# A change to a kernel

A Trainium2 kernel in raw Bass. Each change is traced through the code before it is run; then its result is given, and at the end why.

## The inputs

From the reference program:

~~~python
D_MODEL = 1024
BATCH = 1
SEQ = 256
DEPTH = 2
N_MIXERS = 2
CONV_WIDTH = 31
SSM_GROUP = 16
SSM_GROUPS = D_MODEL // SSM_GROUP
SSM_STATE = 64
DT_MIN = 1e-3
DT_MAX = 1e-1
D_FF_DENSE = 2816
N_EXPERTS = 8
TOP_K = 2
D_FF_EXPERT = 3584
NORM_EPS = 1e-6
N_CONV_LAYERS = (DEPTH + 1) // 2
N_SSM_LAYERS = DEPTH // 2
kernel_name = "hybrid_conformer_s5_moe_adaln"
F32 = jnp.float32
~~~

The reference program's inputs, by name, type and shape:

~~~text
x: float32 [1, 256, 1024]
c: float32 [1, 1024]
mod_w: float32 [2, 1024, 6144]
mod_b: float32 [2, 6144]
norm1_g: float32 [2, 1024]
norm2_g: float32 [2, 1024]
conv_w_pw1: float32 [1, 1024, 2048]
conv_b_pw1: float32 [1, 2048]
conv_w_dw: float32 [1, 31, 1024]
conv_b_dw: float32 [1, 1024]
conv_ln_g: float32 [1, 1024]
conv_ln_b: float32 [1, 1024]
conv_w_pw2: float32 [1, 1024, 1024]
conv_b_pw2: float32 [1, 1024]
ssm_a_re: float32 [1, 64, 64]
ssm_a_im: float32 [1, 64, 64]
ssm_log_dt: float32 [1, 64]
ssm_b_re: float32 [1, 64, 64, 16]
ssm_b_im: float32 [1, 64, 64, 16]
ssm_c_re: float32 [1, 64, 16, 64]
ssm_c_im: float32 [1, 64, 16, 64]
ssm_d: float32 [1, 1024]
ssm_w_glu: float32 [1, 1024, 2048]
ssm_b_glu: float32 [1, 2048]
ffn_w_gate: float32 [1, 1024, 2816]
ffn_w_up: float32 [1, 1024, 2816]
ffn_w_down: float32 [1, 2816, 1024]
moe_w_router: float32 [1, 1024, 8]
moe_b_router: float32 [1, 8]
moe_w_gate: float32 [1, 8, 1024, 3584]
moe_w_up: float32 [1, 8, 1024, 3584]
moe_w_down: float32 [1, 8, 3584, 1024]
final_norm_g: float32 [1024]
~~~

## The kernel

This version passes the check below. Parts that the changes do not touch are left out, as marked.

~~~python
from contextlib import ExitStack
import numpy as np
import concourse.bass as bass
from concourse import mybir
F32 = mybir.dt.float32
F32R = mybir.dt.float32r
I32 = mybir.dt.int32
ACT = mybir.ActivationFunctionType
ALU = mybir.AluOpType
AX = mybir.AxisListType
P = 128
D, T, DEPTH = 1024, 256, 2
KC = D // P
TB = T // P
# ... lines 15 to 23 stand in the diff
EARLY_SLOTS = 4
# ... lines 25 to 27 left out
CONV_MODS, NORM_MODS, FFN_MODS, S5_MODS = 2, 4, 6, 8
FFN_MOD_BLOCKS = (2, 4, 6, 8)
def early_stream():
# ... lines 31 to 35 left out
    late = mods[2 * FFN_MODS:2 * S5_MODS]
# ... lines 37 to 46 left out
    tiles += [("glu", q) for q in range(4)]
# ... lines 48 to 71 left out
UNITS = split_units()
UNIT = {x: n for n, x in enumerate(UNITS)}
# ... lines 74 to 91 left out
HW = 2048
# ... lines 93 to 107 left out
ROWS = {}
# ... lines 109 to 120 left out
def trunk(nc, x, c, mod_w, mod_b, norm1_g, norm2_g, w_pw1, b_pw1, w_dw, b_dw, ln_g, ln_b, w_pw2,
# ... lines 122 to 124 left out
    with ctx:
        BASE = 16512
        def at(name, shape, offset, dtype=F32):
            return nc.alloc_sbuf_tensor_at(name, shape, dtype, offset=BASE + offset)
        def sem(name):
            return ctx.enter_context(nc.semaphore(name))
        KB = 1024
# ... lines 132 to 134 left out
        LOW = 80 * KB
        bbT = [at(f"bbT_{n}", [P, KC, P], LOW + 4 * KB * n) for n, _ in enumerate("ri")]
        cT = [at(f"cT_{n}", [P, KC, P], LOW + 8 * KB + 4 * KB * n) for n, _ in enumerate("ri")]
        modacc = at("modacc", [P, 2, 512], LOW + 16 * KB)
        diag = at("diag", [P, 2, PE_TAPS, P], LOW + 24 * KB)
        tapped = at("tapped", [P, TAP_RING, T], LOW + 20 * KB)
        tapsum = at("tapsum", [P, 2, T], LOW + 28 * KB)
# ... lines 142 to 151 stand in the diff
        upad = at("upad", [P, KC, PAD], B + 8 * KB)
        conv = at("conv", [P, KC, T], B + 17 * KB + 512)
        rows = at("rows", [P, len(ROW_TILES), P], B + 26 * KB)
        braw = [at(f"braw_{n}", [P, TILES, GC], B + 29 * KB + 2 * KB * n) for n in range(2)]
        bblk = [at(f"bblk_{n}", [P, TILES, 2 * GC], B + 33 * KB + 4 * KB * n) for n in range(2)]
# ... lines 157 to 166 stand in the diff
        sq_late = at("sq_late", [P, KC, T], B + 40 * KB)
        y_tok = at("y_tok", [P, TB, D], B + 48 * KB)
        g2_row = at("g2_row", [P, D], B + 56 * KB)
        y_exp = at("y_exp", [P, D], B + 60 * KB)
# ... lines 171 to 174 left out
        yT = at("yT", [P, KC, T], 184 * KB)
# ... lines 176 to 180 left out
        M = 192 * KB
        ident = at("ident", [P, P], M)
# ... lines 183 to 187 left out
        cond_late = at("cond_late", [P, KC, 32], M + 1024 + 512)
        zeros = at("zeros", [P, P], M + 1024 + 512)
        sum_col = at("sum_col", [P, 1], M + 4224)
        modraw = at("modraw", [P, DEPTH * 6, KC], M + 15616)
# ... lines 192 to 198 stand in the diff
        selT = at("selT", [P, T], M + 10048, F32R)
        yx_hi = at("yx_hi", [P, 512], M + 4256, F32R)
        tmp = at("tmp", [P, 2, 512], M + 11072)
# ... lines 202 to 227 left out
        psum = [ctx.enter_context(nc.psum_tensor(f"bank{n}", [P, 512], F32)) for n in range(8)]
        def col(name, i=0):
            tile, r, _ = ROWS[name]
            return cols[:, tile, r + i:r + i + 1]
        def colv(name, i, n):
            tile, r, _ = ROWS[name]
# ... lines 234 to 240 left out
        def unit_views(u):
# ... lines 242 to 251 left out
                w, lo = (t[:, :, k * 256:(k + 1) * 256].rearrange("p k (g n) -> p k g n", g=2) for t in (w, lo))
# ... lines 253 to 260 stand in the diff
        rows_t, cols_ready = sem("rows_t"), sem("cols_ready")
        cond_ready, sum_col_ready = sem("cond_ready"), sem("sum_col_ready")
        x_t, h_ready = sem("x_t"), sem("h_ready")
        mod_part, mod_acc, mod_sum, mod_raw, modc_ready = (
            sem(n) for n in ("mod_part", "mod_acc", "mod_sum", "mod_raw", "modc_ready"))
        ab_ready = sem("ab_ready")
        sq_ready, sum_ready, var_ready, std_ready = (sem(n) for n in ("sq_ready", "sum_ready", "var_ready", "std_ready"))
        raw_ready, y_ready = sem("raw_ready"), sem("y_ready")
# ... lines 269 to 276 left out
        tapped_ready, tapsum_ready = sem("tapped_ready"), sem("tapsum_ready")
        diag_made, taps_done = sem("diag_made"), sem("taps_done")
        chain, tap, rot = sem("chain"), sem("tap"), sem("rot")
        blk_ready, blk_t, blk_c = sem("blk_ready"), sem("blk_t"), sem("blk_c")
        trig_in, trig, trig_out = sem("trig_in"), sem("trig"), sem("trig_out")
# ... lines 282 to 291 stand in the diff
        tok_t, tok_c, exp2_in, exp2 = sem("tok_t"), sem("tok_c"), sem("exp2_in"), sem("exp2")
# ... lines 293 to 306 left out
        zeros_ready, now_ready, acc_half = sem("zeros_ready"), sem("now_ready"), sem("acc_half")
# ... lines 308 to 314 stand in the diff
            if m < 2 * S5_MODS:
                return psum[6], psum[7], tmp[:, :, T:2 * T]
            return psum[6], psum[7], modacc_s5[:, :].rearrange("p (a n) -> p a n", a=2)
        def mc(l, v, kc=None):
# ... lines 319 to 344 left out
        def load_rows(eng, names):
            for name in names:
                tile, r, k = ROWS[name]
                dst = ldt_rows[r:r + k, 0:2] if name == "log_dt" else rows[r:r + k, tile, :]
                eng.dma_start(dst, row_srcs[name]).then_inc(rows_in, 16)
        @block.sync
        def _(sp):
            sp.dma_start(x_tok[:, 0, :], x[0, 0:P, :]).then_inc(x_in, 16)
            load_rows(sp, ROW_NAMES[1::2])
            for n, (kind, i) in enumerate(STREAM):
# ... lines 355 to 363 stand in the diff
                a = arr[slot_of(n)]
                if kind == "mod":
                    (l, v), h = MOD_ORDER[i // 2], i % 2
                    src = mod_w[l, :, v * D + h * 512:v * D + (h + 1) * 512]
                    sp.dma_start(early(n, KC), src.rearrange("(k p) n -> p k n", p=P)).then_inc(a, 16)
                elif kind in ("pw1", "glu"):
                    w = w_pw1 if kind == "pw1" else w_glu
                    for g in range(2):
                        src = w[0, :, g * D + i * 256:g * D + (i + 1) * 256]
                        sp.dma_start(early(n, KC)[:, :, g * 256:(g + 1) * 256],
                                     src.rearrange("(k p) n -> p k n", p=P)).then_inc(a, 16)
                elif kind == "gu":
                    for g, w in enumerate((w_gate, w_up)):
                        src = w[0, :, i * 256:(i + 1) * 256]
                        sp.dma_start(early(n, KC)[:, :, g * 256:(g + 1) * 256],
                                     src.rearrange("(k p) n -> p k n", p=P)).then_inc(a, 16)
                elif kind == "pw2":
                    src = w_pw2[0, :, i * 512:(i + 1) * 512]
                    sp.dma_start(early(n, KC), src.rearrange("(k p) n -> p k n", p=P)).then_inc(a, 16)
                else:
                    src = w_down[0, i * 256:(i + 1) * 256, :]
# ... lines 385 to 415 left out
            sp.wait_ge(lo_ready, total * NH)
            sp.dma_start(fin_g[:, :], final_g.rearrange("(a n) -> a n", a=1).broadcast_to([P, D])).then_inc(fg_in, 16)
            for tb in range(TB):
                sp.wait_ge(fin_ready, tb + 1)
                sp.dma_start(out[0, tb * P:(tb + 1) * P, :], acc[:, tb, :]).then_inc(out_done, 16)
            sp.wait_ge(out_done, 16 * TB)
        @block.gpsimd
        def _(pool):
            pool.memset(ident[:, :], 0.0).then_inc(pool_own, 1)
            pool.memset(ones[:, :], 1.0).then_inc(consts, 1)
# ... lines 426 to 441 stand in the diff
                pool.wait_ge(tapped_ready, q + 1)
                o = tapsum[:, n % 2, :]
                if k > 1:
                    pool.wait_ge(tapsum_ready, tap_adds(q) - 1)
# ... lines 446 to 455 stand in the diff
                pool.wait_ge(pool_own, own)
                pool.tensor_scalar(tabs[:, n, :], tabs[:, n, :], MAGIC, None, ALU.subtract).then_inc(rnd_ready, 1)
                if n >= 2:
                    pool.wait_ge(sin_ready, n - 1)
                    pool.tensor_scalar(tabc[:, n - 2, :], tabc[:, n - 2, :], -2.0, 1.0,
                                       ALU.mult, ALU.add).then_inc(tab_ready, 1)
            for n in (TILES - 2, TILES - 1):
                pool.wait_ge(sin_ready, n + 1)
# ... lines 464 to 479 stand in the diff
            pool.wait_ge(pool_own, own + 1)
            pool.affine_select(out=tri[:, :], in_=tri[:, :], compare_op=ALU.is_ge, fill=0.0,
                               base=0, pattern=[[1, P]], channel_multiplier=-1).then_inc(consts, 1)
        @block.scalar
        def _(act):
            load_rows(act, ROW_NAMES[0::2])
            act.dma_start(x_tok[:, 1, :], x[0, P:2 * P, :]).then_inc(x_in, 16)
# ... lines 487 to 504 left out
            def split_hi(u):
                t = WHERE[UNITS[u][:2]]
                act.wait_ge(arr[slot_of(t)], arrived_count(t))
                if u >= 2:
                    name, count = unit_used(u - 2)
                    act.wait_ge(CONSUMED[name], count)
                w, _, hi = unit_views(u)
                act.activation(hi, w, ACT.Copy).then_inc(ehi_ready, 1)
            def y_split_hi(dst, g, ready, count):
                act.wait_ge(ready, count)
                act.activation(dst[:, 4 * g:4 * g + 4, :], yT[:, 4 * g:4 * g + 4, :], ACT.Copy).then_inc(yhi_ready, 1)
# ... lines 516 to 522 left out
            def mod_copy(m):
                act.wait_ge(mod_part, m + 1)
                bank, _, dst = mod_place(m)
                if m >= 2:
                    act.wait_ge(mod_sum, m - 1)
                act.activation(dst, bank[:, :].rearrange("p (a n) -> p a n", a=2), ACT.Copy).then_inc(mod_acc, 1)
            def mod_vector(k):
                act.wait_ge(mod_sum, 2 * k + 2)
                act.activation(modraw[:, k, :], mod_place(2 * k)[1][:, 0:KC], ACT.Copy).then_inc(mod_raw, 1)
            def s5_copies(ns):
# ... lines 533 to 539 stand in the diff
            act.wait_ge(trig_in, 1)
            act.activation(sp5[:, 11, :], sp5[:, 8, :], ACT.Sin).then_inc(trig, 1)
            act.activation(sp5[:, 12, :], sp5[:, 8, :], ACT.Sin, scale=0.5).then_inc(trig, 1)
# ... lines 543 to 563 left out
            def sigmoids(k0, bias):
# ... lines 565 to 567 left out
                for n in range(KC):
# ... lines 569 to 582 left out
                    if k0 == 0 and n % 4 == 3:
                        mod_vector(m // 2)
# ... lines 585 to 590 stand in the diff
            root(1)
            mod_copy(2 * NORM_MODS)
            mod_copy(2 * NORM_MODS + 1)
            shifted(1, ACT.Silu, lambda kc: col("ln_g", kc), lambda kc: col("ln_b", kc), conv, split=True)
            mod_vector(NORM_MODS)
            act.activation(cond_late[:, :, :], cond[:, :, :], ACT.Copy).then_inc(cond_ready, 1)
            act.wait_ge(ab_ready, 3)
            for n in range(KC):
# ... lines 599 to 601 left out
                act.activation(tmp[:, n % 2, 0:T], psum[4 + n % 2][:, 0:T], ACT.Identity,
                               scale=mc(0, G1, n), bias=ab[:, 2, n:n + 1]).then_inc(pw2_tmp, 1)
# ... lines 604 to 611 left out
            mod_vector(NORM_MODS + 1)
            def sin_tables(n):
                act.wait_ge(frac_ready, n + 1)
# ... lines 615 to 623 stand in the diff
                    act.wait_ge(gu_done, f + 1)
                    if f >= 2:
                        act.wait_ge(hid_ready, f - 1)
                    act.activation(tmp[:, f % 2, 0:T], psum[4 + f % 2][:, 0:T], ACT.Silu).then_inc(gsil, 1)
# ... lines 628 to 631 left out
                    act.activation(hid_hi[:, f % 4, :], hid[:, f % 4, :], ACT.Copy).then_inc(hidhi_ready, 1)
# ... lines 633 to 640 left out
                if b in FFN_MOD_BLOCKS and m % 2:
                    mod_vector(m // 2)
            squares(hT, sq, h3_ready, lambda kc: kc + 1)
# ... lines 644 to 665 stand in the diff
            act.dma_start(wr[:, :, :], w_router[0].rearrange("(k p) e -> p k e", p=P)).then_inc(wr_in, 16)
            act.dma_start(bcol[:, :], b_router.rearrange("a e -> e a")).then_inc(wr_in, 16)
            squares(hT, sq_late, h4_ready, lambda kc: kc + 1)
            root(4)
            for n in range(2):
                act.wait_ge(g2_done, n + 1)
                act.activation(g2_row[:, n * 512:(n + 1) * 512], psum[4 + n][:, :], ACT.Copy).then_inc(g2row_ready, 1)
# ... lines 673 to 677 left out
            for n in range(8):
# ... lines 679 to 682 left out
                src = psum[n % 4][:, :]
                dst = (acc if n < 4 else y_tok)[:, (n // 2) % 2, (n % 2) * 512:(n % 2) * 512 + 512]
# ... lines 685 to 766 left out
        def _(v):
            links = [0]
            def link(ins):
                links[0] += 1
                ins.then_inc(chain, 1)
                v.wait_ge(chain, links[0])
# ... lines 773 to 784 left out
            def q(n):
                return sp5[:, n, :]
# ... lines 787 to 862 left out
# ... lines 863 to 884 stand in the diff
            for n in range(KC):
                v.wait_ge(sig_ready, n + 1)
                v.scalar_tensor_tensor(upad[:, n, TAPS - 1:PAD], psum[4 + n % 2][:, 0:T], col("b_pw1", n),
                                       tmp[:, n % 2, 0:T], ALU.add, ALU.mult).then_inc(pair_used, 1)
# ... lines 889 to 925 left out
            for n in range(KC):
                v.wait_ge(pw2_tmp, n + 1)
                v.tensor_tensor(hT[:, n, :], hT[:, n, :], tmp[:, n % 2, 0:T], ALU.add).then_inc(h2_ready, 1)
# ... lines 929 to 932 left out
            scaled(yT, hT)
# ... lines 934 to 939 stand in the diff
                for f in (2 * b, 2 * b + 1):
# ... lines 941 to 947 left out
                    v.tensor_tensor(hid_lo[:, f % 4, :], hid[:, f % 4, :], hid_hi[:, f % 4, :].bitcast(F32),
                                    ALU.subtract).then_inc(hidlo_ready, 1)
# ... lines 950 to 968 left out
# ... lines 969 to 1019 stand in the diff
            for k in range(S5_MODS, len(MOD_ORDER)):
                mod_bias(k)
            gain_cols(4, 1, SC2, "norm2_g")
            for n in range(KC):
                v.wait_ge(sig_ready, KC + n + 1)
                v.scalar_tensor_tensor(tmp[:, n % 2, T:2 * T], psum[4 + n % 2][:, 0:T], col("b_glu", n),
                                       tmp[:, n % 2, 0:T], ALU.add, ALU.mult).then_inc(pair_used, 1)
# ... lines 1027 to 1221 left out
        def _(pe):
# ... lines 1223 to 1243 left out
            def split_product(out, u, high, k):
                _, lo, hi = unit_views(u)
# ... lines 1246 to 1252 left out
            def split_pairs():
                for n in range(KC):
# ... lines 1255 to 1259 left out
                    for g in range(2):
# ... lines 1261 to 1274 stand in the diff
                for n in range(KC):
# ... lines 1276 to 1312 left out
            def mod_partial(m):
                n = WHERE[("mod", m)]
                bank = mod_place(m)[0]
                pe.wait_ge(arr[slot_of(n)], arrived_count(n))
                if m >= 2:
                    pe.wait_ge(mod_acc, m - 1 if 2 <= m < 2 * FFN_MODS else m)
                w, cc = early(n, KC), cond if m < 2 * FFN_MODS else cond_late
                for first in (True, False):
                    for j in range(4):
                        kc = 2 * j + (not first)
                        ins = mm(bank[32 * j:32 * j + 32, :], cc[:, kc, :], w[:, kc, :],
                                 start=first, stop=not first)
                ins.then_inc(mod_part, 1)
            def mod_sums(m):
                _, bank, part = mod_place(m)
                k, h = m // 2, m % 2
                if k and h == 0:
                    pe.wait_ge(mod_raw, k)
                pe.wait_ge(mod_acc, m + 1)
                for o in range(4):
                    ins = mm(bank[:, 4 * h + o:4 * h + o + 1], part[:, o // 2, (o % 2) * P:(o % 2) * P + P],
                             sum_col[:, :], start=True, stop=True)
                ins.then_inc(mod_sum, 1)
# ... lines 1336 to 1343 left out
            pe.wait_ge(sum_col_ready, 1)
# ... lines 1345 to 1354 stand in the diff
                pe.wait_ge(ehi_ready, u + 1)
# ... lines 1356 to 1359 left out
                ins = split_product(psum[4 + n % 2][:, 0:T], u, y_hi, n % 2)
# ... lines 1361 to 1366 stand in the diff
                pe.wait_ge(elo_ready, u + 1)
                for k in range(2):
# ... lines 1369 to 1374 stand in the diff
                            w = (lo if p == 2 else hi)[:, k, n // 4, (n % 4) * P:(n % 4) * P + P]
                            ins = mm(psum[n // 2][:, (n % 2) * T:(n % 2) * T + T], w,
# ... lines 1377 to 1380 left out
            for b in range(FBLOCKS):
# ... lines 1382 to 1399 left out
                if b in FFN_MOD_BLOCKS:
                    mod_sums(m)
# ... lines 1402 to 1446 stand in the diff
                src, tb, h = (hT if n < 4 else yT), (n // 2) % 2, n % 2
# ... lines 1448 to 1646 left out
~~~

## The check

Each version is built for the chip and then run in the instruction-level simulator with its race detector on. The run must end, and the outputs must be finite and agree with the reference within bounds. A version can fail by a data race, a semaphore race, a deadlock, NaN or inf, wrong values, a read of memory that it has not written, or a refusal by the build. The simulator fills memory that was never written with NaN and refuses most reads of bytes that still belong to an earlier tile.

## Change 1, to the kernel above

~~~diff
--- before.py
+++ after.py
@@ -15,9 +15,12 @@
 TAPS = 31
 PE_TAPS, POOL_TAPS = 2, 8
 S5_TURNS = {2: (0, 1), 4: (2, 3, 4), 6: (5, 6, 7)}
+S5_LAST = (8, 9, 10, 11)
 TAP_RING = 4
 GROUPS, GC, NS = 64, 16, 64
 TILES = GROUPS * NS // P
+H = T // 2
+NG = 8
 FD, FE, NE = 2816, 3584, 8
 FBLOCKS = FD // 256
 EPS = 1e-6
@@ -142,10 +145,10 @@
         hid = at("hid", [P, 4, T], LOW + 20 * KB)
         hid_lo = at("hid_lo", [P, 4, T], LOW + 20 * KB, F32R)
         hid_hi = at("hid_hi", [P, 4, T], LOW + 16 * KB, F32R)
-        xrot = at("xrot", [P, 2, 2, 2, T], LOW + 16 * KB)
+        xrot = at("xrot", [P, 2, 2, 4, H], LOW + 16 * KB)
         sq = at("sq", [P, KC, T], LOW + 24 * KB)
         y_hi = at("y_hi", [P, KC, T], LOW + 24 * KB, F32R)
-        prod = at("prod", [P, 4, 2, T], LOW + 24 * KB)
+        prod = at("prod", [P, 2, 2, 4, H], LOW + 24 * KB)
         B = 112 * KB
         x_tok = at("x_tok", [P, TB, D], B)
         PAD = T + TAPS - 1
@@ -157,10 +160,16 @@
         craw = [at(f"craw_{n}", [P, KC, NS], B + 41 * KB + 2 * KB * n) for n in range(2)]
         cblk = [at(f"cblk_{n}", [P, KC, P], B + 45 * KB + 4 * KB * n) for n in range(2)]
         btmp = [at(f"btmp_{n}", [P, TILES, GC], B + 53 * KB + 2 * KB * n) for n in range(4)]
-        tabc = at("tabc", [P, TILES, T], B)
-        tabs = at("tabs", [P, TILES, T], B + 32 * KB)
-        cT_neg = at("cT_neg", [P, KC, P], 64 * KB)
-        z_hi = at("z_hi", [P, KC, T], B, F32R)
+        abT = [at(f"abT_{n}", [P, KC, P], B + 4 * KB * n) for n in range(2)]
+        tabs = at("tabs", [P, TILES, H], B + 8 * KB)
+        tabc = at("tabc", [P, TILES, H], B + 24 * KB)
+        dtc = at("dtc", [P, KC, 32], B + 40 * KB)
+        cts = at("cts", [P, TILES, 32], B + 41 * KB)
+        part = at("part", [P, 4, H], B + 41 * KB)
+        caT = [at(f"caT_{n}", [P, KC, P], B + 45 * KB + 4 * KB * n) for n in range(2)]
+        ddiag = at("ddiag", [P, KC, P], B + 53 * KB)
+        dodd = at("dodd", [P, KC, P], B + 57 * KB)
+        z_hi = at("z_hi", [P, KC, T], B + 8 * KB, F32R)
         whi = at("whi", [P, HI_SLOTS, HW], B, F32R)
         wlo = at("wlo", [P, LO_SLOTS, HW], B + 24 * KB, F32R)
         acc = at("acc", [P, TB, D], B + 40 * KB)
@@ -192,7 +201,7 @@
         sp5 = at("sp5", [P, 20, TILES], M + 4256)
         sp5i = at("sp5i", [P, TILES], M + 6816, I32)
         masks = at("masks", [P, 4], M + 6944)
-        iota_t = at("iota_t", [P, T], M + 6976)
+        iota_t = at("iota_t", [P, H], M + 6976)
         nrm = at("nrm", [P, 3, T], M + 8000)
         modacc_s5 = at("modacc_s5", [P, 512], M + 8000)
         sel = at("sel", [P, TB, P], M + 8000)
@@ -253,8 +262,8 @@
             else:
                 w, lo = (t.rearrange("p k (g n) -> p k g n", g=2)[:, :, :, k * P:(k + 1) * P] for t in (w, lo))
             return w, lo, hi.rearrange("p (k g n) -> p k g n", k=KC, g=2)
-        x_in, rows_in, s5_in, wr_in, fg_in, out_done = (
-            sem(n) for n in ("x_in", "rows_in", "s5_in", "wr_in", "fg_in", "out_done"))
+        x_in, rows_in, s5b_in, s5c_in, wr_in, fg_in, out_done = (
+            sem(n) for n in ("x_in", "rows_in", "s5b_in", "s5c_in", "wr_in", "fg_in", "out_done"))
         arr = [sem(f"arr{n}") for n in range(EARLY_SLOTS)]
         consts = sem("consts")
         rows_ready = sem("rows_ready")
@@ -282,10 +291,11 @@
         rnd_ready, frac_ready, sin_ready, tab_ready = (sem(n) for n in ("rnd_ready", "frac_ready", "sin_ready", "tab_ready"))
         act_own, pool_own = sem("act_own"), sem("pool_own")
         ones_pad = sem("ones_pad")
-        bu_done, rotated, scan_ready, prod_p, prod_used, ys_pre, z_ready = (
-            sem(n) for n in ("bu_done", "rotated", "scan_ready", "prod_p", "prod_used",
-                             "ys_pre", "z_ready"))
-        cneg_ready, prod_v = sem("cneg_ready"), sem("prod_v")
+        bu_done, rotated, scan_ready, prod_p, prod_used, z_ready = (
+            sem(n) for n in ("bu_done", "rotated", "scan_ready", "prod_p", "prod_used", "z_ready"))
+        prod_v, part_v = sem("prod_v"), sem("part_v")
+        f_ready, weighed, part_ready = sem("f_ready"), sem("weighed"), sem("part_ready")
+        dt_done, dt_ready, s5_weights = sem("dt_done"), sem("dt_ready"), sem("s5_weights")
         log_done, rank_done, mask_ready, diag_ready, g2_done = (
             sem(n) for n in ("log_done", "rank_done", "mask_ready", "diag_ready", "g2_done"))
         logT_ready, logit_t = sem("logT_ready"), sem("logit_t")
@@ -308,7 +318,6 @@
         block = ctx.enter_context(nc.Block())
         S5_TABLE_ORDER = [(2 * m + k) * 4 + q for m in range(4) for q in range(4) for k in range(2)]
         TABLES_AT = [0, 4, 4] + [3] * 8
-        NB = 16
         def mod_place(m):
             if m < 2 * FFN_MODS:
                 return psum[3 + 3 * (m % 2)], psum[2], modacc[:, m % 2, :].rearrange("p (a n) -> p a n", a=2)
@@ -355,9 +364,9 @@
                 prev = n - EARLY_SLOTS
                 if n == WHERE[("pw1", 0)] + 1:
                     for n, w in enumerate((b_re, b_im)):
-                        sp.dma_start(braw[n][:, :, :], w[0].rearrange("g s c -> (g s) c").rearrange("(i p) c -> p i c", p=P)).then_inc(s5_in, 16)
+                        sp.dma_start(braw[n][:, :, :], w[0].rearrange("g s c -> (g s) c").rearrange("(i p) c -> p i c", p=P)).then_inc(s5b_in, 16)
                     for n, w in enumerate((c_re, c_im)):
-                        sp.dma_start(craw[n][:, :, :], w[0].rearrange("g c s -> (g c) s").rearrange("(k p) s -> p k s", p=P)).then_inc(s5_in, 16)
+                        sp.dma_start(craw[n][:, :, :], w[0].rearrange("g c s -> (g c) s").rearrange("(k p) s -> p k s", p=P)).then_inc(s5c_in, 16)
                 if prev >= 0:
                     name, count = consumed(prev)
                     sp.wait_ge(CONSUMED[name], count)
@@ -426,16 +435,49 @@
             pool.wait_ge(pool_own, 1)
             pool.affine_select(out=ident[:, :], in_=ident[:, :], compare_op=ALU.not_equal, fill=1.0,
                                base=0, pattern=[[-1, P]], channel_multiplier=1).then_inc(consts, 1)
-            pool.iota(iota_t[:, :], pattern=[[1, T]], base=0, channel_multiplier=0,
+            pool.iota(iota_t[:, :], pattern=[[2, H]], base=0, channel_multiplier=0,
                       allow_small_or_imprecise_dtypes=True).then_inc(consts, 1)
             pool.memset(upad[:, :, 0:TAPS - 1], 0.0).then_inc(ones_pad, 1)
             for n in range(2):
                 pool.memset(bblk[n][:, :, :], 0.0).then_inc(ones_pad, 1)
             pool.iota(iota_e[:, :], pattern=[[1, NE]], base=0, channel_multiplier=0,
                       allow_small_or_imprecise_dtypes=True).then_inc(consts, 1)
+            def b_parts(fr, fi):
+                for t, (f, w) in enumerate(((fr, 0), (fi, 1), (fr, 1), (fi, 0))):
+                    pool.tensor_tensor(btmp[t][:, :, :], sp5[:, f, :].unsqueeze(2).broadcast_to([P, TILES, GC]),
+                                       braw[w][:, :, :], ALU.mult).then_inc(weighed, 1)
+            def b_blocks(weights, adds, blocks):
+                pool.wait_ge(weighed, weights)
+                pool.wait_ge(tapsum_ready, adds)
+                for g in range(2):
+                    pr, cr = slice(64 * g, 64 * g + 64), slice(GC * g, GC * g + GC)
+                    pool.tensor_tensor(bblk[0][pr, :, cr], btmp[0][pr, :, :], btmp[1][pr, :, :], ALU.subtract).then_inc(blk_ready, 1)
+                    blocks += 1
+                    pool.wait_ge(blk_ready, blocks)
+                    pool.tensor_tensor(bblk[1][pr, :, cr], btmp[2][pr, :, :], btmp[3][pr, :, :], ALU.add).then_inc(blk_ready, 1)
+                    blocks += 1
+                    pool.wait_ge(blk_ready, blocks)
+            pool.wait_ge(f_ready, 1)
+            pool.wait_ge(s5b_in, 32)
+            b_parts(3, 4)
             for q in range(KC * POOL_TAPS):
                 n, k = q // POOL_TAPS, q % POOL_TAPS
                 if k == 0:
+                    if n == 1:
+                        pool.wait_ge(ones_pad, 3)
+                        b_blocks(4, POOL_TAPS - 1, 0)
+                    if n == 2:
+                        pool.wait_ge(s5c_in, 32)
+                        for c2 in range(2):
+                            for g in range(2):
+                                pool.tensor_scalar(cblk[c2][:, :, g * NS:(g + 1) * NS], craw[c2][:, :, :],
+                                                   masks[:, 2 * c2 + g:2 * c2 + g + 1], None, ALU.mult).then_inc(blk_ready, 1)
+                    if n == 4:
+                        pool.wait_ge(blk_ready, 4)
+                        b_parts(17, 18)
+                    if n == 5:
+                        pool.wait_ge(blk_t, 4)
+                        b_blocks(8, 5 * (POOL_TAPS - 1), 8)
                     continue
                 if k == 1 and n >= 2:
                     pool.wait_ge(conv_ready, n - 1)
@@ -446,10 +488,39 @@
                 pool.tensor_tensor(o, tapped[:, (q - 1) % TAP_RING, :] if k == 1 else o,
                                    tapped[:, q % TAP_RING, :], ALU.add).then_inc(tapsum_ready, 1)
             pool.wait_ge(trig_out, 1)
-            pool.wait_ge(y_ready, 2 * KC)
-            pool.wait_ge(blk_c, 8)
+            pool.wait_ge(y_ready, 3 * KC)
+            pool.wait_ge(blk_c, 12)
             own = 1
+            ctv = [cT[c2][:, :, :].rearrange("p k (q c) -> p (k q) c", c=32) for c2 in range(2)]
+            cav = [caT[c2][:, :, :].rearrange("p k (q c) -> p (k q) c", c=32) for c2 in range(2)]
+            ar, ai = (sp5[:, f, :].unsqueeze(2).broadcast_to([P, TILES, 32]) for f in (9, 16))
             for n, i in enumerate(S5_TABLE_ORDER):
+                if n == 6:
+                    pool.tensor_tensor(cav[0], ctv[0], ar, ALU.mult).then_inc(pool_own, 1)
+                    pool.tensor_tensor(cts[:, :, :], ctv[1], ai, ALU.mult).then_inc(pool_own, 1)
+                    own += 2
+                    pool.wait_ge(pool_own, own)
+                    pool.tensor_tensor(cav[0], cav[0], cts[:, :, :], ALU.add).then_inc(s5_weights, 1)
+                if n == 12:
+                    pool.wait_ge(s5_weights, 1)
+                    pool.tensor_tensor(cav[1], ctv[1], ar, ALU.mult).then_inc(pool_own, 1)
+                    pool.tensor_tensor(cts[:, :, :], ctv[0], ai, ALU.mult).then_inc(pool_own, 1)
+                    own += 2
+                    pool.wait_ge(pool_own, own)
+                    pool.tensor_tensor(cav[1], cav[1], cts[:, :, :], ALU.subtract).then_inc(s5_weights, 1)
+                if n == 18:
+                    pool.memset(dodd[:, :, :], 0.0).then_inc(pool_own, 1)
+                    for kc in range(KC):
+                        pool.tensor_scalar(ddiag[:, kc, :], ident[:, :], col("ssm_d", kc), None, ALU.mult).then_inc(s5_weights, 1)
+                    own += 1
+                if n == 22:
+                    pool.wait_ge(dt_ready, 1)
+                    pool.wait_ge(tab_ready, n - 2)
+                    for qq in range(4):
+                        rq = slice(32 * qq, 32 * qq + 32)
+                        pool.wait_ge(s5_weights, 2 + KC + qq)
+                        pool.tensor_tensor(dodd[rq, :, rq], dtc[rq, :, :], ddiag[rq, :, rq], ALU.add).then_inc(s5_weights, 1)
+                    pool.wait_ge(s5_weights, 2 + KC + 4)
                 pool.tensor_scalar(tabs[:, n, :], iota_t[:, :], sp5[:, 10, i:i + 1], MAGIC,
                                    ALU.mult, ALU.add).then_inc(pool_own, 1)
                 own += 1
@@ -464,16 +535,24 @@
                 pool.tensor_scalar(tabc[:, n, :], tabc[:, n, :], -2.0, 1.0,
                                    ALU.mult, ALU.add).then_inc(tab_ready, 1)
             pool.wait_ge(tab_ready, TILES)
-            for b in range(NB):
-                pool.wait_ge(scan_ready, 4 * (b + 1))
-                xr, xi = xrot[:, b % 2, 0, :, :], xrot[:, b % 2, 1, :, :]
-                tc, ts = tabc[:, 2 * b:2 * b + 2, :], tabs[:, 2 * b:2 * b + 2, :]
-                for t, (tab, x_) in enumerate(((tc, xr), (ts, xi), (ts, xr), (tc, xi))):
-                    if b == NB - 1 and t >= 2:
+            parts = 0
+            for g in range(NG):
+                pool.wait_ge(scan_ready, 8 * (g + 1))
+                xr, xi = xrot[:, g % 2, 0, :, :], xrot[:, g % 2, 1, :, :]
+                tc, ts = tabc[:, 4 * g:4 * g + 4, :], tabs[:, 4 * g:4 * g + 4, :]
+                for c2, (t0, t1, op) in enumerate(((tc, ts, ALU.subtract), (ts, tc, ALU.add))):
+                    if g == NG - 1 and c2:
                         break
-                    if b:
-                        pool.wait_ge(prod_used, 4 * (b - 1) + t + 1)
-                    pool.tensor_tensor(prod[:, t, :, :], tab, x_, ALU.mult).then_inc(prod_p, 1)
+                    s = prod[:, g % 2, c2, :, :]
+                    if g >= 2:
+                        pool.wait_ge(prod_used, 2 * (g - 2) + c2 + 1)
+                    if parts:
+                        pool.wait_ge(prod_p, parts // 2)
+                    pool.tensor_tensor(s, t0, xr, ALU.mult).then_inc(part_ready, 1)
+                    pool.tensor_tensor(part[:, :, :], t1, xi, ALU.mult).then_inc(part_ready, 1)
+                    parts += 2
+                    pool.wait_ge(part_ready, parts)
+                    pool.tensor_tensor(s, s, part[:, :, :], op).then_inc(prod_p, 1)
             pool.iota(iota_s[:, :], pattern=[[1, P]], base=0, channel_multiplier=0,
                       allow_small_or_imprecise_dtypes=True).then_inc(consts, 1)
             pool.memset(tri[:, :], 1.0).then_inc(pool_own, 1)
@@ -533,7 +612,7 @@
                 for n in ns:
                     act.wait_ge(blk_t, n + 1)
                     src = psum[3 + 3 * (n % 2)][:, :].rearrange("p (k s) -> p k s", k=4)
-                    dst = (bbT[n // 2] if n < 4 else cT[n // 2 - 2])[:, (n % 2) * 4:(n % 2) * 4 + 4, :]
+                    dst = (abT + cT + bbT)[n // 2][:, (n % 2) * 4:(n % 2) * 4 + 4, :]
                     act.activation(dst, src, ACT.Copy).then_inc(blk_c, 1)
             squares(hT, sq, h_ready, lambda kc: kc // 2 + 1)
             root(0)
@@ -585,6 +664,7 @@
                     if k0 and n + 2 < KC:
                         split_hi(UNIT[("glu", 0, 0)] + n + 2)
             sigmoids(0, lambda n: col("b_pw1", KC + n))
+            s5_copies(S5_LAST)
             split_hi(0)
             split_hi(1)
             squares(conv, sq, cent_ready, lambda kc: kc + 1)
@@ -615,9 +695,9 @@
                 act.activation(tabs[:, n, :], tabc[:, n, :], ACT.Sin, scale=6.2831840).then_inc(act_own, 1)
                 if n >= 2:
                     act.wait_ge(sin_ready, n - 1)
-                act.activation(nrm[:, n % 2, :], tabc[:, n, :], ACT.Sin, scale=3.14159265).then_inc(act_own, 1)
+                act.activation(nrm[:, n % 2, 0:H], tabc[:, n, :], ACT.Sin, scale=3.14159265).then_inc(act_own, 1)
                 act.wait_ge(act_own, 2 * n + 2)
-                act.activation(tabc[:, n, :], nrm[:, n % 2, :], ACT.Square).then_inc(sin_ready, 1)
+                act.activation(tabc[:, n, :], nrm[:, n % 2, 0:H], ACT.Square).then_inc(sin_ready, 1)
             made = 0
             for b in range(FBLOCKS):
                 for f in (2 * b, 2 * b + 1):
@@ -644,22 +724,23 @@
             root(3)
             act.wait_ge(ab_ready, 4)
             shifted(3, ACT.Identity, lambda kc: ab[:, 3, kc:kc + 1], lambda kc: mc(1, SH1, kc), yT)
-            act.wait_ge(blk_c, 8)
-            act.activation(cT_neg[:, :, :], cT[0][:, :, :], ACT.Copy, scale=-1.0).then_inc(cneg_ready, 1)
-            kc = 0
-            for b in range(NB):
-                if b % 2 == 0:
-                    mod_copy(2 * S5_MODS + b // 2)
-                    if b % 4 == 2:
-                        mod_vector(S5_MODS + b // 4)
-                for _ in range(2 * (b in (5, 9, 13)) + 2 * (b == NB - 1)):
-                    act.wait_ge(ys_pre, kc + 1)
-                    act.activation(yT[:, kc, :], yT[:, kc, :], ACT.Gelu_apprx_tanh).then_inc(z_ready, 1)
-                    kc += 1
-                    if kc % 4 == 0:
-                        y_split_hi(z_hi, kc // 4 - 1, z_ready, kc)
-                if b == NB - 2:
-                    split_hi(UNIT[("glu", 0, 0)])
+            def gelus(m):
+                act.wait_ge(prod_used, 4 * m + 4)
+                for k in range(2):
+                    kc = 2 * m + k
+                    act.activation(yT[:, kc, :].rearrange("p (j r) -> p r j", r=2),
+                                   psum[4 + m % 2][:, k * T:(k + 1) * T].rearrange("p (r j) -> p r j", r=2),
+                                   ACT.Gelu_apprx_tanh).then_inc(z_ready, 1)
+                if m % 2:
+                    y_split_hi(z_hi, m // 2, z_ready, 2 * m + 2)
+            for g in range(NG):
+                mod_copy(2 * S5_MODS + g)
+                if g % 2:
+                    mod_vector(S5_MODS + g // 2)
+                elif g:
+                    gelus(g // 2 - 1)
+            split_hi(UNIT[("glu", 0, 0)])
+            gelus(3)
             assert UNIT[("glu", 0, 1)] % 2 == 0
             split_hi(UNIT[("glu", 0, 1)])
             sigmoids(KC, lambda n: col("b_glu", KC + n))
@@ -863,22 +944,18 @@
             link(v.tensor_tensor(q(2), q(15), aim, ALU.mult))
             link(v.tensor_tensor(q(1), q(1), q(2), ALU.subtract))
             link(v.tensor_tensor(q(18), q(1), q(0), ALU.mult))
+            link(v.tensor_scalar(q(9), q(15), 1.0, None, ALU.add))
+            link(v.tensor_tensor(q(3), q(9), q(17), ALU.mult))
+            link(v.tensor_tensor(q(0), q(16), q(18), ALU.mult))
+            link(v.tensor_tensor(q(3), q(3), q(0), ALU.subtract))
+            link(v.tensor_tensor(q(4), q(9), q(18), ALU.mult))
+            link(v.tensor_tensor(q(1), q(16), q(17), ALU.mult))
+            link(v.tensor_tensor(q(4), q(4), q(1), ALU.add))
+            v.tensor_tensor(q(19), q(5), q(5), ALU.mult).then_inc(f_ready, 1)
+            v.wait_ge(f_ready, 1)
             mod_bias(0)
             gain_cols(0, 0, SC1, "norm1_g")
             mod_bias(1)
-            v.wait_ge(s5_in, 64)
-            fr, fi = (q(n).unsqueeze(2).broadcast_to([P, TILES, GC]) for n in (17, 18))
-            for t, (f, w) in enumerate(((fr, 0), (fi, 1), (fr, 1), (fi, 0))):
-                link(v.tensor_tensor(btmp[t][:, :, :], f, braw[w][:, :, :], ALU.mult))
-            v.wait_ge(ones_pad, 3)
-            for g in range(2):
-                pr, cr = slice(64 * g, 64 * g + 64), slice(GC * g, GC * g + GC)
-                v.tensor_tensor(bblk[0][pr, :, cr], btmp[0][pr, :, :], btmp[1][pr, :, :], ALU.subtract).then_inc(blk_ready, 1)
-                v.tensor_tensor(bblk[1][pr, :, cr], btmp[2][pr, :, :], btmp[3][pr, :, :], ALU.add).then_inc(blk_ready, 1)
-            for n in range(2):
-                for g in range(2):
-                    v.tensor_scalar(cblk[n][:, :, g * NS:(g + 1) * NS], craw[n][:, :, :],
-                                    masks[:, 2 * n + g:2 * n + g + 1], None, ALU.mult).then_inc(blk_ready, 1)
             DVE_STEPS = TAPS - DVE_FROM + 2
             v.wait_ge(ones_pad, 1)
             v.wait_ge(x_t, 4)
@@ -934,6 +1011,8 @@
             for g in range(2):
                 y_split_lo(y_hi, 2 + g)
             split_lo(5)
+            v.wait_ge(dt_done, 1)
+            v.tensor_copy(dtc[:, :, :].rearrange("p k c -> p (k c)"), psum[3][:, 0:T]).then_inc(dt_ready, 1)
             mod_bias(NORM_MODS + 1)
             made = 0
             for b in range(FBLOCKS):
@@ -969,51 +1048,42 @@
             rsqrt(3)
             scaled(yT, hT)
             v.wait_ge(tab_ready, TILES)
-            ta, tb_ = tmp[:, 0, :], tmp[:, 1, :]
-            for b in range(NB):
-                m, qq = b // 4, b % 4
-                ur, ui = psum[(b % 2) * 2][:, :], psum[(b % 2) * 2 + 1][:, :]
-                tc = tabc[:, 2 * b:2 * b + 2, :].rearrange("p a t -> p (a t)")
-                ts = tabs[:, 2 * b:2 * b + 2, :].rearrange("p a t -> p (a t)")
-                xr = xrot[:, b % 2, 0, :, :].rearrange("p a t -> p (a t)")
-                xi = xrot[:, b % 2, 1, :, :].rearrange("p a t -> p (a t)")
-                v.wait_ge(bu_done, b + 1)
-                v.tensor_tensor(ta, ur, tc, ALU.mult).then_inc(rot, 1)
-                v.tensor_tensor(tb_, ur, ts, ALU.mult).then_inc(rot, 1)
-                v.wait_ge(rot, 4 * b + 2)
-                v.tensor_tensor(ur, ui, ts, ALU.mult).then_inc(rot, 1)
-                v.wait_ge(rot, 4 * b + 3)
-                v.tensor_tensor(ui, ui, tc, ALU.mult).then_inc(rot, 1)
-                v.tensor_tensor(ur, ta, ur, ALU.add).then_inc(rotated, 1)
-                v.wait_ge(rot, 4 * b + 4)
-                v.tensor_tensor(ui, ui, tb_, ALU.subtract).then_inc(rotated, 1)
-                if b >= 2:
-                    v.wait_ge(prod_p, 4 * (b - 1))
-                v.wait_ge(rotated, 2 * b + 2)
-                for k in range(2):
-                    i = (2 * m + k) * 4 + qq
-                    mag = sp5[:, 5, i:i + 1].broadcast_to([P, T])
+            for g in range(NG):
+                tab2 = [[t[:, 4 * g + 2 * q2:4 * g + 2 * q2 + 2, :].rearrange("p a t -> p (a t)")
+                         .unsqueeze(1).broadcast_to([P, 2, T]) for t in (tabc, tabs)] for q2 in range(2)]
+                v.wait_ge(bu_done, g + 1)
+                for q2, (tc, ts) in enumerate(tab2):
+                    bank = psum[2 * (g % 2) + q2]
+                    both = bank[:, :].rearrange("p (c t) -> p c t", c=2)
+                    turned = tmp[:, q2, :]
+                    r0 = 8 * g + 4 * q2
+                    v.tensor_tensor(turned.rearrange("p (c t) -> p c t", c=2), both, ts, ALU.mult).then_inc(rotated, 1)
+                    v.wait_ge(rotated, r0 + 1)
+                    v.tensor_tensor(both, both, tc, ALU.mult).then_inc(rotated, 1)
+                    v.wait_ge(rotated, r0 + 2)
+                    v.tensor_tensor(bank[:, 0:T], bank[:, 0:T], turned[:, T:2 * T], ALU.add).then_inc(rotated, 1)
+                    v.tensor_tensor(bank[:, T:2 * T], bank[:, T:2 * T], turned[:, 0:T], ALU.subtract).then_inc(rotated, 1)
+                if g >= 2:
+                    v.wait_ge(prod_p, 2 * (g - 1))
+                for q2 in range(2):
+                    v.wait_ge(rotated, 8 * g + 4 * q2 + 4)
                     for c2 in range(2):
-                        v.tensor_tensor_scan(xrot[:, b % 2, c2, k, :], mag, (ur, ui)[c2][:, k * T:(k + 1) * T],
-                                             0.0, ALU.mult, ALU.add).then_inc(scan_ready, 1)
-                if b % 4 == 1 and b > 1:
-                    mm = b // 4 - 1
-                    v.wait_ge(prod_used, 16 * (mm + 1))
-                    for k in range(2):
-                        kc = 2 * mm + k
-                        v.scalar_tensor_tensor(yT[:, kc, :], yT[:, kc, :], col("ssm_d", kc),
-                                               psum[4 + mm % 2][:, k * T:(k + 1) * T], ALU.mult, ALU.add).then_inc(ys_pre, 1)
-            v.wait_ge(scan_ready, 4 * NB)
-            for t in (2, 3):
-                v.wait_ge(prod_used, 4 * (NB - 2) + t + 1)
-                v.tensor_tensor(prod[:, t, :, :].rearrange("p a t -> p (a t)"), ts if t == 2 else tc,
-                                xr if t == 2 else xi, ALU.mult).then_inc(prod_v, 1)
+                        for k in range(2):
+                            i = S5_TABLE_ORDER[4 * g + 2 * q2 + k]
+                            mag = sp5[:, 19, i:i + 1].broadcast_to([P, H])
+                            v.tensor_tensor_scan(xrot[:, g % 2, c2, 2 * q2 + k, :], mag,
+                                                 psum[2 * (g % 2) + q2][:, c2 * T + k * H:c2 * T + (k + 1) * H],
+                                                 0.0, ALU.mult, ALU.add).then_inc(scan_ready, 1)
+            v.wait_ge(scan_ready, 8 * NG)
+            v.wait_ge(prod_used, 2 * (NG - 2))
+            last = 4 * (NG - 1)
+            v.tensor_tensor(prod[:, 1, 1, :, :], tabs[:, last:last + 4, :], xrot[:, 1, 0, :, :], ALU.mult).then_inc(part_v, 1)
+            v.tensor_tensor(tmp[:, 0, :].rearrange("p (a t) -> p a t", a=4), tabc[:, last:last + 4, :],
+                            xrot[:, 1, 1, :, :], ALU.mult).then_inc(part_v, 1)
+            v.wait_ge(part_v, 2)
+            v.tensor_tensor(prod[:, 1, 1, :, :], prod[:, 1, 1, :, :], tmp[:, 0, :].rearrange("p (a t) -> p a t", a=4),
+                            ALU.add).then_inc(prod_v, 1)
             y_split_lo(z_hi, 4)
-            v.wait_ge(prod_used, 4 * NB)
-            for k in range(2):
-                kc = 6 + k
-                v.scalar_tensor_tensor(yT[:, kc, :], yT[:, kc, :], col("ssm_d", kc),
-                                       psum[5][:, k * T:(k + 1) * T], ALU.mult, ALU.add).then_inc(ys_pre, 1)
             split_lo(UNIT[("glu", 0, 0)])
             y_split_lo(z_hi, 5)
             split_lo(UNIT[("glu", 0, 1)])
@@ -1261,14 +1331,14 @@
                         ins = split_product(psum[4 + n % 2][:, g * T:(g + 1) * T], u, z_hi, g)
                     ins.then_inc(pair_done, 1)
             def s5_transposes(ns):
-                pe.wait_ge(blk_ready, 8)
                 for n in ns:
+                    pe.wait_ge(blk_ready, 4 * (n // 4) + 4)
                     if n >= 2:
                         pe.wait_ge(blk_c, n - 1)
-                    src = bblk[n // 2] if n < 4 else cblk[n // 2 - 2]
+                    src = (bblk + cblk + bblk)[n // 2]
                     for k in range(4):
                         kc = (n % 2) * 4 + k
-                        a = src[:, 4 * kc:4 * kc + 4, :].rearrange("p i c -> p (i c)") if n < 4 else src[:, kc, :]
+                        a = src[:, kc, :] if n // 4 == 1 else src[:, 4 * kc:4 * kc + 4, :].rearrange("p i c -> p (i c)")
                         ins = nc.tensor.transpose(psum[3 + 3 * (n % 2)][:, k * P:(k + 1) * P], a, ident[:, :])
                     ins.then_inc(blk_t, 1)
             def pairs():
@@ -1345,10 +1415,12 @@
             mod_tiles(0, 2 * CONV_MODS)
             pe.wait_ge(h_ready, 4)
             pairs()
+            pe.wait_ge(mod_acc, 2 * NORM_MODS)
+            s5_transposes(S5_LAST)
+            pe.wait_ge(blk_c, 12)
             sums(0, conv_ready, conv, mean_sum, psum[6])
             pe.wait_ge(cent_ready, 1)
             sums(KC, sq_ready, sq, sum_ready)
-            pe.wait_ge(blk_c, 8)
             mod_tiles(2 * NORM_MODS, 2 * NORM_MODS + 2)
             for n in range(KC):
                 u = UNIT[("pw2", n // 4, n // 2 % 2)]
@@ -1361,6 +1433,14 @@
                 ins.then_inc(pw2_done, 1)
             sums(2 * KC, sq_ready, conv, sum_ready)
             mod_tiles(2 * NORM_MODS + 2, 2 * FFN_MODS)
+            pe.wait_ge(mod_acc, 2 * FFN_MODS)
+            for kc in range(KC):
+                for c2 in range(2):
+                    for qq in range(4):
+                        rq = slice(32 * qq, 32 * qq + 32)
+                        ins = mm(psum[3][rq, 32 * kc:32 * kc + 32], bblk[c2][:, 4 * kc + qq, :], cT[c2][:, kc, rq],
+                                 start=kc == 0 and c2 == 0, stop=c2 == 1, skip_group_check=True)
+            ins.then_inc(dt_done, 1)
             def down(b):
                 u = UNIT[("down", b, 0)]
                 _, lo, hi = unit_views(u)
@@ -1369,6 +1449,7 @@
                     f = 2 * b + k
                     if f == 0:
                         pe.wait_ge(mod_raw, FFN_MODS)
+                        pe.wait_ge(dt_ready, 1)
                     pe.wait_ge(hidlo_ready, f + 1)
                     for n in range(KC):
                         for p in range(3):
@@ -1402,45 +1483,60 @@
             down(FBLOCKS - 1)
             pe.wait_ge(mod_raw, S5_MODS)
             sums(3 * KC, sq_ready, sq, sum_ready)
-            def b_products(b):
-                m, qq = b // 4, b % 4
-                if b >= 2:
-                    pe.wait_ge(scan_ready, 4 * (b - 1))
+            def b_products(g):
+                m, h = g // 2, g % 2
+                if g >= 2:
+                    pe.wait_ge(scan_ready, 8 * (g - 1))
+                pe.wait_ge(y_ready, 3 * KC + 2 * m + 2)
                 for k in range(2):
-                    kc = 2 * m + k
-                    pe.wait_ge(y_ready, 3 * KC + kc + 1)
-                    rows_q = slice(32 * qq, 32 * qq + 32)
+                    u = yT[:, 2 * m + k, :].rearrange("p (j r) -> p r j", r=2)
                     for c2 in range(2):
-                        ins = mm(psum[(b % 2) * 2 + c2][:, k * T:(k + 1) * T], bbT[c2][rows_q, kc, :],
-                                 yT[rows_q, kc, :], start=True, stop=True)
+                        for late in range(2):
+                            w = (bbT, abT)[late][c2]
+                            for q2 in range(2):
+                                rq = slice(32 * (2 * h + q2), 32 * (2 * h + q2) + 32)
+                                o = c2 * T + k * H
+                                ins = mm(psum[2 * (g % 2) + q2][:, o + late:o + H], w[rq, 2 * m + k, :],
+                                         u[rq, late, 0:H - late], start=k == 0 and c2 == 0 and late == 0,
+                                         stop=late == 1, skip_group_check=True)
                 ins.then_inc(bu_done, 1)
-            def c_products(b):
-                m, qq = b // 4, b % 4
-                if qq == 0 and m >= 2:
-                    pe.wait_ge(ys_pre, 2 * (m - 1))
-                for t, c_ in enumerate((cT[0], cT_neg, cT[1], cT[1])):
-                    if b == NB - 1 and t >= 2:
-                        pe.wait_ge(prod_v, t - 1)
+            def d_products(m):
+                if m >= 2:
+                    pe.wait_ge(z_ready, 2 * (m - 1))
+                for k in range(2):
+                    u = yT[:, 2 * m + k, :].rearrange("p (j r) -> p r j", r=2)
+                    for r in range(2):
+                        mm(psum[4 + m % 2][:, k * T + r * H:k * T + (r + 1) * H], (ddiag, dodd)[r][:, 2 * m + k, :],
+                           u[:, r, :], start=k == 0 and r == 0, stop=False, skip_group_check=True)
+            def c_products(g):
+                m, h = g // 2, g % 2
+                for c2 in range(2):
+                    if g == NG - 1 and c2:
+                        pe.wait_ge(prod_v, 1)
                     else:
-                        pe.wait_ge(prod_p, 4 * b + t + 1)
-                    for k in range(2):
-                        ins = mm(psum[4 + m % 2][32 * qq:32 * qq + 32, k * T:(k + 1) * T],
-                                 c_[:, 2 * m + k, 32 * qq:32 * qq + 32], prod[:, t, k, :],
-                                 start=t == 0 and k == 0, stop=t == 3, skip_group_check=True)
+                        pe.wait_ge(prod_p, 2 * g + c2 + 1)
+                    for r in range(2):
+                        w = (cT, caT)[r][c2]
+                        for k in range(2):
+                            for q2 in range(2):
+                                rq = slice(32 * (2 * h + q2), 32 * (2 * h + q2) + 32)
+                                ins = mm(psum[4 + m % 2][rq, k * T + r * H:k * T + (r + 1) * H], w[:, 2 * m + k, rq],
+                                         prod[:, g % 2, c2, 2 * q2 + k, :], start=False, stop=c2 == 1,
+                                         skip_group_check=True)
                     ins.then_inc(prod_used, 1)
             b_products(0)
             b_products(1)
-            pe.wait_ge(cneg_ready, 1)
-            for b in range(NB):
-                if b + 2 < NB:
-                    b_products(b + 2)
-                if b % 2 == 0:
-                    if b == 0:
-                        pe.wait_ge(y_ready, 4 * KC)
-                    mod_partial(2 * S5_MODS + b // 2)
-                c_products(b)
-                if b % 2 == 0:
-                    mod_sums(2 * S5_MODS + b // 2)
+            pe.wait_ge(s5_weights, 2 + KC + 4)
+            for g in range(NG):
+                if g + 2 < NG:
+                    b_products(g + 2)
+                if g == 0:
+                    pe.wait_ge(y_ready, 4 * KC)
+                mod_partial(2 * S5_MODS + g)
+                if g % 2 == 0:
+                    d_products(g // 2)
+                c_products(g)
+                mod_sums(2 * S5_MODS + g)
             def token_major(n):
                 if n >= 4:
                     pe.wait_ge(tok_c, n - 3)
~~~

### Trace

1. The hunks, in order.
   - Constants: S5_LAST, H=128, NG=8.
   - Layout: `xrot` and `prod` become 8 KiB pair-step buffers. `tabs` moves to B+8..24K and `tabc` to B+24..40K. New are `abT`, `dtc`, `cts`, `part`, `caT`, `ddiag` and `dodd`; `z_hi` moves to B+8K and `iota_t` halves.
   - Semaphores: s5_in splits into s5b_in and s5c_in. f_ready, weighed, part_ready, part_v, dt_done, dt_ready and s5_weights are new; ys_pre and cneg_ready go.
   - SP: the two S5 loads count apart.
   - Pool: B and C blocks are built between taps; `caT`, `ddiag` and `dodd` between tables; the products are complete complex products.
   - Scalar: 12 transposed copies, half-width tables, `gelus` straight from PSUM.
   - Vector: a·f and |a|², the `dtc` copy, new rotation and scans.
   - PE: S5_LAST, the direct-term products in psum[3], new b/d/c products.

2. Is the arithmetic still the same recurrence? Even states obey x[2j] = a²x[2j-2] + ab·u[2j-1] + b·u[2j]. `w[rq...]` with `o + late:o + H` against `u[rq, late, 0:H - late]` puts the odd input j-1 at column j. `mag` is q(19) = q(5)². `iota_t` steps by 2. Odd outputs need C·a·x[2j] + (C·b + d)·u[2j+1]. The removed use of cT, cT_neg and cT[1] shows that cT[1] carries −Im C. So `ctv[0]*ar + ctv[1]*ai` is Re(Ca) and `ctv[1]*ar - ctv[0]*ai` is −Im(Ca), given q(15)=Re a−1 and q(16)=Im a, whose lines are left out. The algebra agrees.

3. Do table indices match? Entry 4g+2q2+k, with m=g//2 and q=2h+q2, is 8m+2q+k, the S5_TABLE_ORDER position. For g=3, q2=1, k=0 it is 14: m=1, q=3, k=0. Rotation gives `both*tc` plus the swapped `turned`: ur·tc+ui·ts and ui·tc−ur·ts. Both agree with the old formulas.

4. PSUM flags in b_products. Each q2 has its own bank 2(g%2)+q2, so different row tiles never share a bank. The start matmul is the first in each bank (k=0, c2=0, late=0); the `late=1` write adds to columns 1..127, whose bits are set. Later k and c2 find clear bits and overwrite, as the Trainium skill describes for has_written. Reuse waits `scan_ready, 8*(g-1)`: g=2 waits 8, g=7 waits 48, and the scans are the last readers. Closed.

5. d and c products. `start=k == 0 and r == 0` covers all 128 partitions, so all four quadrants of bank 4+m%2 are cleared; the three other column runs overwrite. c_products then accumulate with start=False. Bank reuse at m=2 waits z_ready 2 (gelus(0) gives 2), at m=3 z_ready 4. `gelus(m)` waits prod_used 4m+4, exactly the count after g=2m+1. The in-place yT write comes after all PE reads of those two chunks.

6. Circular wait in that loop? At g=2 PE does mod_partial(18), d_products(1) and c_products(2), then mod_sums(18) needs mod_raw 9 and mod_acc 19. Scalar gave the former with mod_vector(8) at g=1 and gives the latter before gelus(0), which needs only prod_used 4. At g=4 d_products(2) needs gelus(0), issued at Scalar's g=2. At g=6 it needs gelus(1), issued at g=4 with prod_used 8 already met. m runs 16..23, all 24 tiles. No cycle.

7. Product hand-off. Pool gives 15 prod_p; `2*g + c2 + 1` reaches 15 at g=7, c2=0, and the sixteenth comes through prod_v. Slot reuse at g=2 waits prod_used 1 and 2. `part` is rewritten only after `prod_p, parts // 2`. xrot reuse waits `prod_p, 2*(g-1)`, which covers g−2. The Vector tail writes slot 1 after prod_used 12, when g=5 is finished. Its `tmp` use is past every read of `turned`, since the scans waited on rotated.

8. Vector rotation hazards: `rotated, r0+1` orders the PSUM in-place multiply after the `turned` read; r0+2 orders the two adds. Each takes one PSUM and one SBUF input, so the single-PSUM-input rule holds. The scans' wait of 8g+4q2+4 orders the next trip's `tmp` write too.

9. Could tables overwrite live bytes? `tabs` covers upad and conv; Pool now waits `y_ready, 3*KC`, after the third norm, whose sums have read conv. `tabc` tiles 18..31 cover `bblk` (B+33K up), read by the direct-term matmuls. The frac lines are left out, but the printed Vector code waits `dt_done` before the FFN block loop that starts `made = 0`; Scalar's table writes follow frac_ready. `dtc` at B+40K covers the tail of bblk[1] and is written after dt_done. z_hi covers tabs tiles 0..15: the first half is written after prod_used 8 and needs tiles 0..7 dead; the second comes after 16. `abT` at B..8K stays clear of z_hi.

10. Pool scratch. `cts` covers craw, whose readers precede the wait on blk_ready 9 and up; `caT` covers cblk after blk_c 12; `ddiag` and `dodd` cover btmp, read before blk_ready 12. s5_weights counts 1, 2, then 2+8, then +4 =14, which is PE's wait. The memset of dodd goes through pool_own, waited at n=18. dt_ready does not depend on Pool's later tables, so n=22 is not circular.

11. Direct term: psum[3] is free after `mod_acc, 12`. Each quadrant's first matmul has start; every later kc finds clear columns. `down` waits dt_ready before it touches psum[3]. bblk then holds the f·b version, because PE waited blk_ready 12 in S5_LAST.

12. Block building and transposes: weighed 4, then 8; blk_ready 4, 8, 12 match `4*(n//4)+4`. bblk is rebuilt after blk_t 4. S5_LAST waits mod_acc 8, so psum[3] and psum[6] are free, and `sums(0...)` follows blk_c 12. Can turn 2 of the pairs loop wait on Pool, which waits for channel 0's taps, which wait on Scalar and on PE? blk_ready 4 needs tapsum 7. The lines deciding the lag of Scalar's taps are left out; channel 0's pair at least precedes turn 2. No cycle is visible. The writer of `masks` is also left out.

13. The printed counts, aliases and flags all close. The riskiest new access is the tabc overwrite of bblk, closed by `v.wait_ge(dt_done, 1)`. The remaining doubt is a hang between Pool's tap-paced blocks and PE's turns, which the printed lines do not show. The expectation is that the version passes.

Verdict before the run: it passes the check (chance of passing: 75 in 100).

### Result

The version passed the check. It also gave the right result on a Trainium2 chip.

## Why change 1 passed

A near version failed with a data race:

~~~text
RaceCondition: Serialization hazard (Pool instruction with Q7 core 4 reading SBUF partitions 64-79 then Pool instruction with Q7 core 0 reading SBUF partitions 64-79): the earlier instruction is Pool instruction #24 and engine Pool is only synchronized with Pool instructions through #23 when the current instruction issues; two Q7 cores both reading, or both writing, the same 16 SBUF partitions at the same time can corrupt data and hang the Pool engine (seen on trn2 hardware). Make the Pool engine wait for the earlier instruction's completion before it issues the current one.
Earlier instruction:
[cut]
~~~

From that version to this one:

~~~diff
--- before.py
+++ after.py
@@ -443,17 +443,22 @@
             pool.iota(iota_e[:, :], pattern=[[1, NE]], base=0, channel_multiplier=0,
                       allow_small_or_imprecise_dtypes=True).then_inc(consts, 1)
-            def b_parts(first, fr, fi):
+            def b_parts(fr, fi):
                 for t, (f, w) in enumerate(((fr, 0), (fi, 1), (fr, 1), (fi, 0))):
                     pool.tensor_tensor(btmp[t][:, :, :], sp5[:, f, :].unsqueeze(2).broadcast_to([P, TILES, GC]),
                                        braw[w][:, :, :], ALU.mult).then_inc(weighed, 1)
-            def b_blocks(done):
-                pool.wait_ge(weighed, done)
+            def b_blocks(weights, adds, blocks):
+                pool.wait_ge(weighed, weights)
+                pool.wait_ge(tapsum_ready, adds)
                 for g in range(2):
                     pr, cr = slice(64 * g, 64 * g + 64), slice(GC * g, GC * g + GC)
                     pool.tensor_tensor(bblk[0][pr, :, cr], btmp[0][pr, :, :], btmp[1][pr, :, :], ALU.subtract).then_inc(blk_ready, 1)
+                    blocks += 1
+                    pool.wait_ge(blk_ready, blocks)
                     pool.tensor_tensor(bblk[1][pr, :, cr], btmp[2][pr, :, :], btmp[3][pr, :, :], ALU.add).then_inc(blk_ready, 1)
+                    blocks += 1
+                    pool.wait_ge(blk_ready, blocks)
             pool.wait_ge(f_ready, 1)
             pool.wait_ge(s5b_in, 32)
-            b_parts(0, 3, 4)
+            b_parts(3, 4)
             for q in range(KC * POOL_TAPS):
                 n, k = q // POOL_TAPS, q % POOL_TAPS
@@ -461,5 +466,5 @@
                     if n == 1:
                         pool.wait_ge(ones_pad, 3)
-                        b_blocks(4)
+                        b_blocks(4, POOL_TAPS - 1, 0)
                     if n == 2:
                         pool.wait_ge(s5c_in, 32)
@@ -470,8 +475,8 @@
                     if n == 4:
                         pool.wait_ge(blk_ready, 4)
-                        b_parts(4, 17, 18)
+                        b_parts(17, 18)
                     if n == 5:
                         pool.wait_ge(blk_t, 4)
-                        b_blocks(8)
+                        b_blocks(8, 5 * (POOL_TAPS - 1), 8)
                     continue
                 if k == 1 and n >= 2:
@@ -511,8 +516,10 @@
                 if n == 22:
                     pool.wait_ge(dt_ready, 1)
-                    pool.wait_ge(s5_weights, 2 + KC)
+                    pool.wait_ge(tab_ready, n - 2)
                     for qq in range(4):
                         rq = slice(32 * qq, 32 * qq + 32)
+                        pool.wait_ge(s5_weights, 2 + KC + qq)
                         pool.tensor_tensor(dodd[rq, :, rq], dtc[rq, :, :], ddiag[rq, :, rq], ALU.add).then_inc(s5_weights, 1)
+                    pool.wait_ge(s5_weights, 2 + KC + 4)
                 pool.tensor_scalar(tabs[:, n, :], iota_t[:, :], sp5[:, 10, i:i + 1], MAGIC,
                                    ALU.mult, ALU.add).then_inc(pool_own, 1)
~~~

The easiest place to break is the Pool stream where the change mixes 128-partition instructions with ones that start at a later partition. In `b_blocks`, `pr` for g = 1 is 64 to 127, so Q7 core 0 serves 64-79, which core 4 serves in a tap add over all partitions.

The rule comes from the message: two cores must not read, or write, the same 16 partitions at once, so Pool must wait for the earlier instruction. The Trainium skill adds that consecutive Pool instructions are no barrier between the cores.

Of Pool's own counts, each tap add after a channel's first waits only for that of the add before it, and a channel's first add waits for none. After channel 0 the seventh add is therefore unwaited, and `pool.wait_ge(weighed, done)` does not cover it. The near version's message (synchronized through #23, earlier #24) fits that add against a g = 1 block instruction; the pair is likely, since the message cuts it off.

Here `pool.wait_ge(tapsum_ready, adds)` asks for 7 at n = 1 and 35 at n = 5, the full counts. The `blk_ready` waits end each block before a full-width instruction follows. The `dodd` adds, starting at 0, 32, 64 and 96, get the same treatment: `tab_ready` at 20, `s5_weights` at 10 to 13, then 14.

The trace in hindsight. The pass was forecast from counts, aliases and PSUM flags, and those recount correctly: 15 `prod_p` plus one `prod_v`, `s5_weights` 14, `blk_ready` 12, `mod_raw` 9 at g = 2. The risk the near version exposed was never raised: steps 10 and 12 go through these very Pool instructions without asking which core serves which partitions. The pass settles, for the checked run, step 12's doubt about a hang between taps and turns. Step 9 rested partly on the left-out frac lines, step 2 on the left-out writers of q(15) and q(16), and step 12 on the left-out tap pacing and the writer of `masks`.

To carry over. When a change moves work onto Pool with operands that start at partition 32, 64 or 96, check that Pool waits for the last full-width instruction before it, and for the shifted one before the next full-width instruction, even where no data passes between them.
